# A change to a kernel

A Trainium2 kernel in raw Bass. Each change is traced through the code before it is run; then its result is given, and at the end why.

## The inputs

From the reference program:

~~~python
D_MODEL = 1024
BATCH = 1
SEQ = 1024
DEPTH = 2
DEC_BATCH = 8
DEC_SEQ = 8
PAST_LEN = 8192
PAGE_SIZE = 128
N_AB_LAYERS = (DEPTH + 1) // 2
N_CD_LAYERS = DEPTH // 2
D_A = D_MODEL // 2
CONV_A = 3
N_HEADS_B = 8
NOPE_DIM = 64
ROPE_DIM = 32
V_DIM = 64
Q_RANK = 384
KV_RANK = 256
ROPE_THETA = 10000.0
Q_BLOCK = 128
D_C = D_MODEL // 2
CONV_C = 31
D_D = D_MODEL // 2
G_D = 8
CHUNK = 128
D_FF = ((8 * D_MODEL // 3 + 255) // 256) * 256
D_IN_AB = 3 * D_A + Q_RANK + KV_RANK + ROPE_DIM
D_MIX_AB = D_A + N_HEADS_B * V_DIM
D_IN_CD = 2 * D_C + 2 * D_D
D_MIX_CD = D_C + D_D
EPS = 1e-6
NEG_INF = -1e30
SCALE_B = (NOPE_DIM + ROPE_DIM) ** -0.5
kernel_name = 'hybrid_shortconv_mla_conformer_gmlp_step'
~~~

The reference program's inputs, by name, type and shape:

~~~text
x_prompt: float32 [1, 1024, 1024]
x_sample: float32 [8, 8, 1024]
cache_ckv: float32 [1, 640, 128, 256]
cache_kpe: float32 [1, 640, 128, 32]
state_conv_a: float32 [1, 8, 2, 512]
state_conv_c: float32 [1, 8, 30, 512]
page_table: int32 [8, 64]
c_prompt: float32 [1, 1024]
c_sample: float32 [8, 1024]
w_mod: float32 [2, 1024, 6144]
b_mod: float32 [2, 6144]
norm_mix_pre: float32 [2, 1024]
norm_mix_post: float32 [2, 1024]
norm_ffn_pre: float32 [2, 1024]
norm_ffn_post: float32 [2, 1024]
w_in_ab: float32 [1, 1024, 2208]
conv_a_w: float32 [1, 3, 512]
q_norm: float32 [1, 384]
w_q_up: float32 [1, 384, 768]
kv_norm: float32 [1, 256]
w_kv_up: float32 [1, 256, 1024]
w_out_ab: float32 [1, 1024, 1024]
w_in_cd: float32 [1, 1024, 2048]
conv_c_w: float32 [1, 31, 512]
conv_c_b: float32 [1, 512]
ln_c_g: float32 [1, 512]
ln_c_b: float32 [1, 512]
ln_v_g: float32 [1, 512]
ln_v_b: float32 [1, 512]
w_spatial: float32 [1, 8, 128, 128]
b_spatial: float32 [1, 8, 128]
w_out_cd: float32 [1, 1024, 1024]
w_ffn_gate: float32 [2, 1024, 2816]
w_ffn_up: float32 [2, 1024, 2816]
w_ffn_down: float32 [2, 2816, 1024]
~~~

## The kernel

This version passes the check below. Parts that the changes do not touch are left out, as marked.

~~~python
from contextlib import ExitStack
import numpy as np
import concourse.bass as bass
from concourse import mybir
ALU = mybir.AluOpType
ACT = mybir.ActivationFunctionType
AX = mybir.AxisListType
F32 = mybir.dt.float32
F32R = mybir.dt.float32r
I32 = mybir.dt.int32
ds = bass.ds
P = 128
D = 1024
KD = D // P
NPR = 1024
NB, NT = 8, 8
NSA = NB * NT
T = NPR + NSA
Q = T // 4
DA = 512
KA = DA // P
NH, NOPE, ROPE, VD = 8, 64, 32, 64
QR, KR = 384, 256
QH = NOPE + ROPE
# ... lines 25 to 34 left out
SCALE = float(QH) ** -0.5
NEG = -1e30
G4 = 4
NPAIR = NB // 2
# ... lines 39 to 47 left out
M_SHM, M_SCM, M_GM, M_SHF, M_SCF, M_GF = 0, 8, 16, 24, 32, 40
NM = 48
# ... lines 50 to 127 left out
        ins = pe.matmul(c.ps[32 * q:32 * q + 32, bank, 0:Q], c.ones[:, 0:32], sq[:, q * Q:(q + 1) * Q],
                        start=start, stop=stop, skip_group_check=True)
# ... lines 130 to 132 left out
        ins = pe.matmul(c.ps[:, bank + q, 0:Q], c.first_rows[32 * q:32 * q + 32, :], packed[32 * q:32 * q + 32, :],
                        start=True, stop=True)
# ... lines 135 to 144 left out
        self.computed, self.emptied, self.passed = sems(nc, cm, "computed", "emptied", "passed")
# ... lines 146 to 151 left out
    def hi(self, act, u, turn, n, m=P):
# ... lines 153 to 155 left out
    def lo(self, pool, u, turn, m=P):
# ... lines 157 to 167 left out
    def products(self, pe, u, turn, n, HS, m=P):
# ... lines 169 to 171 left out
def three_pass(pe, ps, bank, w, HS, K, col, m, k0=0, k1=None):
# ... lines 173 to 184 left out
class Units:
    P1 = 4 * KD
    LAST = 48 * (NGRP - 1)
    SEAM = LAST + 4 * KD
    END = SEAM + 48
# ... lines 190 to 213 left out
def stage_tail(c, HS, l, w_out, spill, nxt, out, ring, split, w_ahead):
    nc = c.nc
    Y = c.Y
# ... lines 217 to 221 left out
    with Stage(nc) as cm:
# ... lines 223 to 230 left out
        sg = tile(nc, cm, "sg", [P, T])
# ... lines 232 to 247 left out
        sig_done, gated, hid_hi, hid_lo, y_set, f_squared, f_taken, turned, o_copied = sems(
            nc, cm, "sig_done", "gated", "hid_hi", "hid_lo", "y_set", "f_squared", "f_taken", "turned", "o_copied")
# ... lines 250 to 265 left out
        def bank(n):
            return c.ps[:, n % NB6, 0:Q]
        def qs(q):
            return slice(q * Q, (q + 1) * Q)
# ... lines 270 to 513 left out
        def _(act):
            def to_hi(t, slot, u, turn, done):
                if done is not None:
                    act.wait_ge(computed, done)
                act.wait_ge(w_in[u], 16 * turn + 16)
                act.activation(slots[slot][:, 0, :], raw[u][:, :], ACT.Copy).then_inc(w_hi, 1)
# ... lines 520 to 581 left out
            def scaled_high(q, k):
# ... lines 583 to 586 left out
                t, bias, scale = h_next[k % 4][:, 0:n], c.mod[:, m + shift + k, 0:1], c.mod[:, m + part + k, 0:1]
# ... lines 588 to 672 left out
            with act.Fori(1, NGRP - 1) as i:
                def sigmoids(f):
# ... lines 675 to 732 left out
            def next_high(k):
                layer, part, shift = nxt
                act.wait_ge(h_made, 32 + 24 + k + 1)
                act.activation(HS[:, 0, k, 3 * Q:NPR], h_next[k % 4][:, 0:QP], ACT.Identity,
                               bias=c.mod[:, NM * layer + shift + k, 0:1]).then_inc(h_hi, 1)
# ... lines 738 to 763 left out
        def _(pool):
            def to_lo(t, slot, u):
                pool.wait_ge(w_hi, t + 1)
                pool.tensor_tensor(slots[slot][:, 1, :], raw[u][:, :], slots[slot][:, 0, :].bitcast(F32), ALU.subtract
                                   ).then_inc(w_lo, 1)
# ... lines 769 to 839 left out
        def _(dve):
# ... lines 841 to 879 left out
            def fold(p, q):
                j = 4 * p + q
                dve.wait_ge(x_acc, 4 * j + 3)
                dve.tensor_tensor(x_sum[:, 0:Q], x_sum[:, 0:Q], x_sum[:, Q:2 * Q], ALU.add).then_inc(x_acc, 1)
# ... lines 884 to 1020 left out
            def finish(d, q):
                n = U.close(d, q)
                dve.wait_ge(computed, n + 1)
                dve.tensor_tensor(Y[:, d, qs(q)], Y[:, d, qs(q)], bank(n), ALU.add).then_inc(y_set, 1)
                dve.wait_ge(y_set, 8 * q + d + 1)
                dve.sem_inc(freed_dve, 1)
# ... lines 1027 to 1116 left out
MW = 512
# ... lines 1118 to 1123 left out
        ins = pe.matmul(c.ps[CP * kk:CP * kk + CP, bank, :], c.cpad[:, k0 + kk, :], panel[:, kk, :], start=start, stop=stop,
                        skip_group_check=True)
# ... lines 1126 to 1128 left out
def stage_begin(c, X, spill, x_spilled):
    nc = c.nc
    with Stage(nc) as cm:
# ... lines 1132 to 1144 left out
        square = panel[3][:, 0:D // MW, :].rearrange("p k n -> p (k n)")
# ... lines 1146 to 1175 left out
        def _(sp):
# ... lines 1177 to 1199 left out
        def _(pool):
# ... lines 1201 to 1208 left out
        def _(act):
# ... lines 1210 to 1243 left out
        def _(pe):
# ... lines 1245 to 1299 left out
        def _(dve):
# ... lines 1301 to 1347 left out
FRONT = ([("cq", s) for s in range(3)] + [("ckv", s) for s in range(2)] + [("kpe", 0)]
         + [("gi", 0), ("xa", 0), ("gi", 1), ("xa", 1), ("go", 0), ("gi", 2), ("xa", 2), ("go", 1), ("gi", 3), ("xa", 3),
            ("go", 2), ("go", 3)])
def front_column(t):
    kind, s = FRONT[t]
# ... lines 1353 to 1355 left out
def stage_front(c, HS, ya, cq, ckv, kq, tab, ctok, spill, x_spilled):
# ... lines 1357 to 1360 left out
    NFT = len(FRONT)
    NSL, NBK = 4, 5
    N = 4 * NFT
    NTL = NPR // P + 1
    units = [(t, q) for q in range(4) for t in range(NSL)] + [(t, q) for t in range(NSL, NFT) for q in range(4)]
    at = {u: n for n, u in enumerate(units)}
    by_act = [FRONT[t][0] not in ("xa", "go") for t, q in units]
    freed_count = [sum(b == by_act[n] for b in by_act[:n + 1]) for n in range(N)]
# ... lines 1369 to 1377 left out
    with Stage(nc) as cm:
# ... lines 1379 to 1384 left out
        last_t = tile(nc, cm, "z_last_t", [18, DA])
# ... lines 1386 to 1401 left out
        (p_half, p_copied, p_turned, p_summed, p_set, conv_step, last_set, last_turned, last_out, stored) = sems(
            nc, cm, "p_half", "p_copied", "p_turned", "p_summed", "p_set", "conv_step", "last_set", "last_turned",
            "last_out", "stored")
        block = cm.enter_context(nc.Block())
        def qs(q):
            return slice(q * Q, (q + 1) * Q)
        def bank(n):
            return c.ps[:, n % NBK, 0:Q]
        def wait_free(eng, n):
            eng.wait_ge(freed_act if by_act[n] else freed_dve, freed_count[n])
# ... lines 1412 to 1417 left out
        def _(sp):
# ... lines 1419 to 1461 left out
        def _(pe):
# ... lines 1463 to 1535 left out
        def _(act):
# ... lines 1537 to 1539 left out
            def high(q, k):
                n = Q if q < 3 else QP
                act.wait_ge(h_made, 8 * q + k + 1)
                t, bias, scale = hr[k % 4][:, 0:n], c.mod[:, M_SHM + k, 0:1], c.mod[:, M_SCM + k, 0:1]
                act.activation(HS[:, 0, k, q * Q:q * Q + n], t, ACT.Identity, bias=bias, scale=scale)
                act.activation(t, t, ACT.Identity, bias=bias, scale=scale).then_inc(h_hi, 1)
            def to_hi(t):
                if t >= 4:
                    act.wait_ge(computed, hi_after[t] + 1)
                act.wait_ge(w_in[t % 2], 16 * (t // 2 - 1) + 16)
                act.activation(w[t % NSL][:, 0, :], raw[t % 2][:, :], ACT.Copy).then_inc(w_hi, 1)
            def empty(n):
                t, q = units[n]
                kind, s = FRONT[t]
                act.wait_ge(computed, n + 1)
                if kind in ("cq", "ckv"):
                    width = QR if kind == "cq" else KR
                    if s == 0:
                        dst = ss[kind == "ckv"][:, qs(q)]
                    else:
# ... lines 1560 to 1564 left out
                        dst = sq[m % 2]
                    act.activation(dst, bank(n), ACT.Square, scale=width ** -0.5).then_inc(squared, 1)
                    dst = (cq if kind == "cq" else ckv)[:, s, qs(q)]
# ... lines 1568 to 1586 left out
            def copy_tokens(t):
# ... lines 1588 to 1591 left out
                dst = ct[t % 2][:, :] if t < NTL - 1 else ctok[:, :]
# ... lines 1593 to 1620 left out
        def _(pool):
# ... lines 1622 to 1626 left out
            def to_lo(t):
                pool.wait_ge(w_hi, t - 1)
                pool.tensor_tensor(w[t % NSL][:, 1, :], raw[t % 2][:, :], w[t % NSL][:, 0, :].bitcast(F32), ALU.subtract
                                   ).then_inc(w_lo, 1)
            def add(n):
# ... lines 1632 to 1636 left out
                acc = ss[t == 4][:, qs(q)]
# ... lines 1638 to 1651 left out
        def _(dve):
# ... lines 1653 to 1680 left out
            def invert(j):
                r = ss[j // 4][:, qs(j % 4)]
                dve.wait_ge(rooted, j + 1)
                dve.reciprocal(r, r).then_inc(inverse, 1)
# ... lines 1685 to 1698 left out
            def conv(j):
                step = Link(dve, conv_step, STEPS * j)
                yj = ya[:, j, :]
                def tap(n):
                    m = R_CA + KA * n + j
                    return c.par[:, 1, m:m + 1]
# ... lines 1705 to 1718 left out
            def empty(n):
                t, q = units[n]
                kind, s = FRONT[t]
# ... lines 1722 to 1775 left out
def stage_attention(c, cq, ckv, kq, tab, yb, qlat, qpe):
    nc = c.nc
    NQ = NPR // P
    NU = NH * NQ
    NP2 = NU // 2
    with Stage(nc) as cm:
# ... lines 1782 to 1812 left out
        def _(sp):
# ... lines 1814 to 1820 left out
        def _(pe):
# ... lines 1822 to 1914 left out
        def _(act):
# ... lines 1916 to 1954 left out
        def _(dve):
# ... lines 1956 to 1992 left out
            def invert(u):
                s = st[u % 4]
                dve.wait_ge(exped, u + 1)
                dve.reciprocal(s[:, 3:4], s[:, 2:3]).then_inc(inverted, 1)
# ... lines 1997 to 2007 left out
        def _(pool):
# ... lines 2009 to 2015 left out
            for r in range(4):
                pool.tensor_copy(qpe[32 * r:32 * r + 32, :, :, :],
                                 qa[64:96, :, NPR:T].rearrange("p h (b t) -> p b h t", b=NB)).then_inc(qpe_set, 1)
# ... lines 2019 to 2024 left out
def stage_paged(c, ckv, kq, ctok, qlat, qpe, yb, ring, w_next):
# ... lines 2026 to 2031 left out
    with Stage(nc) as cm:
# ... lines 2033 to 2042 left out
        acc = tile(nc, cm, "acc_all", [P, NPAIR, KR])
# ... lines 2044 to 2050 left out
        w_hi, w_lo = sems(nc, cm, "w_hi", "w_lo")
# ... lines 2052 to 2070 left out
        def _(sp):
# ... lines 2072 to 2074 left out
        def _(pool):
            for g in range(G):
                if g - NPB - 2 in AHEAD:
                    t = AHEAD.index(g - NPB - 2)
                    pool.wait_ge(w_hi, t + 1)
                    pool.tensor_tensor(ring[1][:, t, 1, :], ring[0][t][:, :], ring[1][:, t, 0, :].bitcast(F32), ALU.subtract
                                       ).then_inc(w_lo, 1)
# ... lines 2082 to 2098 left out
        def _(pe):
# ... lines 2100 to 2123 left out
            def scores(g):
# ... lines 2125 to 2137 left out
                for j in range(2):
                    for r in range(2):
                        rows = slice(64 * r, 64 * r + 64)
# ... lines 2141 to 2206 left out
        def _(act):
            def copy_t(g):
# ... lines 2209 to 2214 left out
                act.activation(kT[u][:, :, :].rearrange("p e n -> p (e n)"), KT_, ACT.Copy).then_inc(ct_act, 1)
            def copy_p(g):
# ... lines 2217 to 2220 left out
                act.activation(pt[u][:, :], PT_, ACT.Copy).then_inc(pt_set, 1)
# ... lines 2222 to 2231 left out
            for i in range(NPAIR):
                act.activation(own_p[:, i, :], own[:, i * NSA:(i + 1) * NSA], ACT.Exp, bias=own_b[:, i:i + 1],
                               scale=SCALE, accum_out=ls[:, i:i + 1]).then_inc(own_exped, 1)
            act.wait_ge(own_turned, 1)
            act.activation(own_pt[:, :, :].rearrange("p i r -> p (i r)"), ownT, ACT.Copy).then_inc(own_copied, 1)
            copy_t(0)
            copy_t(1)
            for g in range(G):
# ... lines 2240 to 2243 left out
                if g in AHEAD:
                    t = AHEAD.index(g)
                    act.wait_ge(w_in[t], 16)
                    act.activation(ring[1][:, t, 0, :], ring[0][t][:, :], ACT.Copy).then_inc(w_hi, 1)
        @block.vector
        def _(dve):
# ... lines 2250 to 2255 left out
            def maxes(g):
# ... lines 2257 to 2263 left out
                dve.tensor_scalar(mx[u][:, 1:2], mx[u][:, 0:1], -SCALE, None, ALU.mult).then_inc(biased, 1)
# ... lines 2265 to 2309 left out
                                      c.ps[:, 5 + k, :].rearrange("p (b h t) -> p h b t", b=NB, h=NH))
            ins.then_inc(o_copied, 1)
            dve.wait_ge(y_made, 1)
            for e in range(2):
                dve.tensor_copy(yb[64 * e:64 * e + 64, :, NPR:T],
                                c.ps[64 * e:64 * e + 64, e, 0:4 * NSA].rearrange("p (k t) -> p k t", k=4)
# ... lines 2316 to 2321 stand in the diff
TOKENS = [NTL - 1] + list(range(NTL - 1))
# ... lines 2323 to 2331 stand in the diff
    w_d = c.w_in_cd[0]
# ... lines 2333 to 2373 stand in the diff
    with Stage(nc) as cm:
        vn = tile(nc, cm, "v_tok", [P, NTL, DA])
        wmT = tile(nc, cm, "w_sp_t", [P, GD, P])
        wms = tile(nc, cm, "w_sp_s", [NSA, GD, NSA])
        bias = tile(nc, cm, "b_sp", [P, KA, P])
        zl = tile(nc, cm, "glu_3", [P, T])
        pacc = [tile(nc, cm, f"conv_part{u}", [P, T]) for u in range(2)]
        prod = [tile(nc, cm, f"tap_product{u}", [P, T]) for u in range(2)]
        zs = tile(nc, cm, "glu_hist_s", [P, NB, H0 + NT])
        last = tile(nc, cm, "glu_last", [P, KA, H0 + NSA])
        last_t = tile(nc, cm, "glu_last_t", [H0 + NSA, DA])
        stats = tile(nc, cm, "stats", [P, NTL, 6])
        mv = tile(nc, cm, "mean_var", [P, NTL, 2])
        rstd, nmr = mv[:, :, 1], mv[:, :, 0]
        Y = c.Y
        z = [Y[:, KA + j, :] for j in range(3)] + [zl[:, :]]
        gb = Y[0:NSA, KD - 1, 0:2 * DA].rearrange("p (a d) -> p a d", a=2)
# ... lines 2391 to 2397 stand in the diff
            nc, cm, "w_hi", "w_lo", "computed", "freed_act", "freed_dve", "conv_step", "prod_made", "pool_added", "y_set",
            "zs_set", "last_set", "windowed", "s_reduced", "sp_in", "w_turned", "w_masked", "rep_made", "rep_set",
            "bias_set")
        (v_stats, v_aggr, v_root, v_inv, v_norm, vs_step, stored, v_stored, last_turned, last_out, y_stored, cleared) = sems(
            nc, cm, "v_stats", "v_aggr", "v_root", "v_inv", "v_norm", "vs_step", "stored", "v_stored", "last_turned",
            "last_out", "y_stored", "cleared")
        (ln_added, ln_meant, centred, squared, ln_folded, ln_var, ln_root, ln_inv, ln_scaled, sig_done, shifted, yc_set, c_hi,
         c_lo, d_hi, d_lo) = sems(
# ... lines 2406 to 2408 left out
        def qs(q):
            return slice(q * Q, (q + 1) * Q)
        def four(ap):
            return ap.rearrange("p (k n) -> p k n", k=KA)
        def bank(n):
            return c.ps[:, n % NBK, :]
        def wait_free(eng, n):
            eng.wait_ge(freed_act if by_act[n] else freed_dve, freed_count[n])
        def z_ready(eng, j, q=3):
            eng.wait_ge(freed_dve, freed_count[at["a", j, q]])
# ... lines 2419 to 2433 stand in the diff
                if t >= 2:
                    sp.wait_ge(w_lo, t - 1)
                if t < len(CD_TILES):
                    kind, j = CD_TILES[t]
                    src = w_cols(w_d, CD_COLUMN[kind] + j * P)
                else:
                    src = w_cols(w_next, (t - len(CD_TILES)) * P)
# ... lines 2441 to 2450 left out
            sp.dma_start(c.new_c_s[0, :, 0:H0 - NT, :], c.state_conv_c[0, :, NT:H0, :]).then_inc(stored, 16)
# ... lines 2452 to 2457 left out
            sp.wait_ge(last_out, 1)
            sp.dma_start(c.new_c_p[0, 0], last_t[0:H0, :]).then_inc(stored, 16)
            for b in range(NB):
                sp.dma_start(c.new_c_s[0, b, H0 - NT:H0, :], last_t[H0 + b * NT:H0 + (b + 1) * NT, :]).then_inc(stored, 16)
# ... lines 2462 to 2466 left out
        def _(pe):
            def weights(slot, half, k):
                return wall[:, slot, half, k * P:(k + 1) * P]
            def columns(n):
                kind, j, q = CD_UNITS[n]
                t = CD_TILES.index((kind, j))
                pe.wait_ge(w_lo, t + 1)
# ... lines 2474 to 2477 left out
                ins.then_inc(computed, 1)
            def tokens(n):
                t = CD_UNITS[n][1]
                r = rows[t]
                pe.wait_ge(w_lo, 3 * KA)
# ... lines 2483 to 2487 left out
                ins.then_inc(computed, 1)
            def spatial(n):
                t = CD_UNITS[n][1]
                r = rows[t]
                pe.wait_ge(v_norm, TOKENS.index(t) + 1)
# ... lines 2493 to 2499 left out
                ins.then_inc(computed, 1)
            def turn_spatial(h):
                pe.wait_ge(sp_in, 16 * (GD + 3))
                if h:
                    pe.wait_ge(w_masked, 1)
                for g in range(4):
                    ins = pe.transpose(c.ps[:, 5, g * P:(g + 1) * P], wn[:, 4 * h + g, :], c.ident)
                ins.then_inc(w_turned, 1)
# ... lines 2508 to 2511 left out
            def row_sums():
                pe.wait_ge(rep_set, 1)
                for g in range(GD):
                    e = VD * (g % 2)
                    ins = pe.matmul(c.ps[e:e + VD, 5, (g // 2) * P:(g // 2 + 1) * P], c.ones[:, 0:VD], wmT[:, g, :],
                                    start=True, stop=True)
                ins.then_inc(rep_made, 1)
            def turn_last():
                pe.wait_ge(last_set, KA)
                pe.wait_ge(bias_set, KA)
# ... lines 2522 to 2557 stand in the diff
                        spatial(n)
                    else:
                        columns(n)
        @block.scalar
        def _(act):
            def to_hi(t):
                if t >= 4:
                    act.wait_ge(computed, hi_after[t] + 1)
# ... lines 2566 to 2584 stand in the diff
                    act.wait_ge(windowed, CONVC * j)
                act.activation(zs[:, :, 0:H0], c.stc[:, j, :].rearrange("p (b k) -> p b k", k=H0), ACT.Copy)
                act.activation(zs[:, :, H0:H0 + NT], samples(z[j]), ACT.Copy).then_inc(zs_set, 1)
                act.activation(last[:, j, :], z[j][:, NPR - H0:T], ACT.Copy).then_inc(last_set, 1)
            def window_tap(m):
                j, k = m // CONVC, m % CONVC
                if k == 0:
                    act.wait_ge(zs_set, j + 1)
                    if j >= 1:
                        act.wait_ge(s_reduced, j)
# ... lines 2595 to 2597 left out
            def gate(n):
                _, j, q = CD_UNITS[n]
                act.wait_ge(computed, n + 1)
                act.activation(z[j][:, qs(q)], bank(n)[:, 0:Q], ACT.Sigmoid).then_inc(freed_act, 1)
            def root(i):
# ... lines 2603 to 2605 left out
                act.activation(rstd[0:r, t:t + 1], rstd[0:r, t:t + 1], ACT.Sqrt, bias=c.eps[0:r, 0:1]).then_inc(v_root, 1)
            def normalise(i):
                t = TOKENS[i]
                r = rows[t]
                act.wait_ge(v_inv, 2 * i + 2)
                if t in (0, 1):
                    act.wait_ge(w_turned, 2)
                if 4 <= t < 8:
                    act.wait_ge(s_reduced, KA)
                act.activation(vn[0:r, t, :], bank(NV + i)[0:r], ACT.Identity, bias=nmr[0:r, t:t + 1],
# ... lines 2616 to 2649 stand in the diff
                if n == 2:
                    to_hi(2)
                    to_hi(3)
                for j in range(KA):
                    if n == 8 * j + 8:
                        history(j)
                kind = CD_UNITS[n][0]
                if kind == "g":
                    gate(n)
                for m in range(products_by(n - 1), products_by(n)):
                    product(m)
                    if kind == "v" and m == products_by(n - 1):
                        if n > NV:
                            normalise(n - NV - 1)
                        root(n - NV)
                for m in range(windows_by(n - 1), windows_by(n)):
                    window_tap(m)
# ... lines 2667 to 2696 stand in the diff
            def to_lo(t):
                pool.wait_ge(w_hi, t + 1)
# ... lines 2699 to 2756 stand in the diff
                j, d, h = steps[m]
                if j == 0:
                    z_ready(dve, 0, 2 * h + 1)
                    if d >= 1:
                        dve.wait_ge(conv_step, m)
                else:
                    if d == 0:
# ... lines 2764 to 2770 stand in the diff
                if d == 0:
                    cb = c.par[:, 1, R_CB + j:R_CB + j + 1]
                    ins = dve.tensor_scalar(acc, src, tap(j, d), cb, ALU.mult, ALU.add)
                else:
                    ins = dve.scalar_tensor_tensor(out=acc, in0=src, scalar=tap(j, d), in1=acc, op0=ALU.mult, op1=ALU.add)
# ... lines 2776 to 2784 stand in the diff
                dve.tensor_reduce(y, window, AX.X, ALU.add).then_inc(s_reduced, 1)
            def stat(i):
                t = TOKENS[i]
                r = rows[t]
                dve.wait_ge(computed, NV + i + 1)
                dve.bn_stats(stats[0:r, t, :], bank(NV + i)[0:r]).then_inc(v_stats, 1)
                dve.wait_ge(v_stats, i + 1)
                dve.bn_aggr(mv[0:r, t, :], stats[0:r, t, :]).then_inc(v_aggr, 1)
            def invert(i):
                t = TOKENS[i]
                r = rows[t]
                dve.wait_ge(v_root, i + 1)
                dve.reciprocal(rstd[0:r, t:t + 1], rstd[0:r, t:t + 1]).then_inc(v_inv, 1)
                dve.wait_ge(v_inv, 2 * i + 1)
                dve.tensor_scalar(nmr[0:r, t:t + 1], nmr[0:r, t:t + 1], rstd[0:r, t:t + 1], -1.0, ALU.mult, ALU.mult
                                  ).then_inc(v_inv, 1)
# ... lines 2801 to 2806 left out
            def mask(h):
                dve.wait_ge(w_turned, h + 1)
                for g in range(4):
                    ins = dve.tensor_tensor(wmT[:, 4 * h + g, :], c.ps[:, 5, g * P:(g + 1) * P], c.tril, ALU.mult)
                ins.then_inc(w_masked, 1)
# ... lines 2812 to 2824 left out
            def spatial(n):
                t = CD_UNITS[n][1]
                dve.wait_ge(computed, n + 1)
                if n == NS:
                    dve.wait_ge(y_set, 3)
# ... lines 2830 to 2843 left out
                ins.then_inc(freed_dve, 1)
            def take_a(n):
                _, j, q = CD_UNITS[n]
                dve.wait_ge(computed, n + 1)
                dve.wait_ge(freed_act, freed_count[at["g", j, q]])
                dve.tensor_tensor(z[j][:, qs(q)], bank(n)[:, 0:Q], z[j][:, qs(q)], ALU.mult).then_inc(freed_dve, 1)
            def take_u(n):
                _, s, q = CD_UNITS[n]
# ... lines 2852 to 2891 stand in the diff
                        invert(n - NV - 1)
                    if n == NV + 3:
                        sample_rows()
                    stat(n - NV)
                if n == NS:
# ... lines 2897 to 2909 stand in the diff
                    gated(GATED[n])
                if kind == "u":
                    take_u(n)
                if n in LOW_D:
# ... lines 2914 to 2919 stand in the diff
    spill = nc.dram_tensor("x_spill", (P, KD, T), F32).ap()
    with ExitStack() as cm:
        c.ps = cm.enter_context(nc.psum_tensor("ps", [P, 8, 512], F32))
        c.cst = tile(nc, cm, "cst", [P, NC])
        c.ones = tile(nc, cm, "ones", [P, P])
        c.eps = tile(nc, cm, "eps", [P, 1])
# ... lines 2926 to 2931 left out
        c.Y = tile(nc, cm, "Y", [P, KD, T])
# ... lines 2933 to 2940 left out
        c.fold = c.cst[0:18, C_FOLD:C_FOLD + 9]
# ... lines 2942 to 2945 left out
        with ExitStack() as sc:
# ... lines 2947 to 2949 left out
            with ExitStack() as fr:
# ... lines 2951 to 2957 left out
                HS = tile(nc, fr, "HS_in", [P, 2, KD, T], F32R, side="right")
# ... lines 2959 to 2967 left out
        HS = tile(nc, cm, "HS", [P, 2, KD, T], F32R, side="right")
# ... lines 2969 to 3017 left out
~~~

## The check

Each version is built for the chip and then run in the instruction-level simulator with its race detector on. The run must end, and the outputs must be finite and agree with the reference within bounds. A version can fail by a data race, a semaphore race, a deadlock, NaN or inf, wrong values, a read of memory that it has not written, or a refusal by the build. The simulator fills memory that was never written with NaN and refuses most reads of bytes that still belong to an earlier tile. The race detector takes semaphore waits and drains, with what follows from them, as order. Queue order serves between TensorE's matmuls and transposes, except in the row-tile case below; on another engine it does not order a compute instruction's write after an earlier compute instruction's read, whatever the distance. It also counts as data races, when nothing orders them, two engines on one PSUM bank and 32-partition quadrant, reads included; two matmuls from different row tiles of one tiling mode into one bank and quadrant; and two Pool instructions in which different Q7 cores both read or both write the same 16 partitions, the cores being counted from each operand's start partition. A wait on an engine's compute instruction covers its earlier compute instructions. Most reads of SBUF or PSUM bytes last written under another tensor's name are refused, padding included.

## Change 1, to the kernel above

~~~diff
--- before.py
+++ after.py
@@ -2316,6 +2316,7 @@
                                 ).then_inc(y_copied, 1)
 CD_SLOT = (0, 3, 2, 1)
 CD_AHEAD = 5
+CD_ORDER = (2, 3, 0, 1)
 CD_TILES = [(kind, j) for j in range(KA) for kind in ("g", "a")] + [("v", s) for s in CD_SLOT] + [("u", s) for s in CD_SLOT]
 CD_COLUMN = {"a": 0, "g": DA, "u": 2 * DA, "v": 3 * DA}
 NTL = NPR // P + 1
@@ -2323,9 +2324,9 @@
 CD_UNITS = ([(kind, 0, q) for q in range(4) for kind in ("g", "a")]
             + [(kind, j, q) for j in range(1, KA) for kind in ("g", "a") for q in range(4)]
             + [("v", t, 0) for t in TOKENS] + [("s", t, 0) for t in TOKENS]
-            + [("u", s, q) for q in range(4) for s in ((0, 3, 2, 1) if q < 3 else (0, 1, 3, 2))])
+            + [("u", s, q) for q in CD_ORDER for s in ((0, 3, 2, 1) if q != CD_ORDER[3] else (0, 1, 3, 2))])
 CD_AT = {u: n for n, u in enumerate(CD_UNITS)}
-TAPS_P = (8, 10, 13, 16)
+TAPS_P = (10, 12, 12, 13)
 TAPS_V = tuple(CONVC - n for n in TAPS_P)
 def stage_cd(c, HS, ring, w_next):
     nc = c.nc
@@ -2333,41 +2334,54 @@
     H0 = CONVC - 1
     NBK = 5
     N = len(CD_UNITS)
-    NV, NU = CD_AT["v", TOKENS[0], 0], CD_AT["u", 0, 0]
+    NV, NU = CD_AT["v", TOKENS[0], 0], CD_AT["u", 0, CD_ORDER[0]]
     NS = CD_AT["s", TOKENS[0], 0]
     at = CD_AT
     by_act = [u[0] in ("g", "v") for u in CD_UNITS]
     freed_count = [sum(b == by_act[n] for b in by_act[:n + 1]) for n in range(N)]
     HALF = NPR // 2
     steps = [(0, d, h) for h in range(2) for d in range(TAPS_V[0])]
-    steps += [(j, d, h) for j in range(1, KA) for d in range(TAPS_V[j]) for h in range(2)]
-    products = [(j, i) for j in range(KA) for i in range(TAPS_P[j])]
+    steps += [(j, d, h) for j in (1, 2) for d in range(TAPS_V[j]) for h in range(2)]
+    steps += [(3, d, h) for h in (1, 0) for d in range(TAPS_V[3])]
+    products = [(0, i, h) for h in (0, 1) for i in range(TAPS_P[0])]
+    products += [(j, i, None) for j in (1, 2) for i in range(TAPS_P[j])]
+    products += [(3, i, h) for h in (1, 0) for i in range(TAPS_P[3])]
     steps_of = [2 * sum(TAPS_V[:j]) for j in range(KA + 1)]
-    adds_of = [sum(TAPS_P[:j]) - j for j in range(KA + 1)]
+    steps_mid = steps_of[3] + TAPS_V[3]
+    adds_before = [sum(i > 0 for _, i, _ in products[:m]) for m in range(len(products) + 1)]
+    adds_mid = adds_before[len(products) - TAPS_P[3]]
+    adds_all = adds_before[-1]
     raw, wall = ring
     rows = {t: P if t < NTL - 1 else NSA for t in range(NTL)}
     def last_use(t):
         kind, j = CD_TILES[t]
-        return NS - 1 if kind == "v" else at[kind, j, 3]
+        return NS - 1 if kind == "v" else at[kind, j, CD_ORDER[3] if kind == "u" else 3]
     hi_after = {t: last_use(t - 4) for t in range(4, len(CD_TILES) + 1)}
     hi_after[len(CD_TILES) + 1] = last_use(len(CD_TILES) - 1)
     hi_slot = {t: hi_after[t] if t < 12 else NS for t in range(4, len(CD_TILES))}
     def slot(t):
         return CD_SLOT[t % 4] if t < len(CD_TILES) else t - len(CD_TILES)
-    def last_u(q):
-        return NU + KA * q + KA - 1
+    def last_u(i):
+        return NU + KA * i + KA - 1
     def steps_by(n):
         if n < 16:
             return max(0, min(steps_of[1], 4 * (n - 3)))
         if n < NV:
-            return min(steps_of[2], steps_of[1] + 4 * (n - 15)) + max(0, 3 * (n - 25))
-        return min(steps_of[4], steps_of[2] + 18 + 16 * (n - NV + 1) // 3)
+            return steps_of[1] + 59 * (n - 15) // 16
+        return min(steps_of[4], steps_of[1] + 59 + 53 * (n - NV + 1) // 9)
     def products_by(n):
         if n < 16:
-            return max(0, n - 7)
+            return max(0, min(20, 2 * (n - 4)))
         if n < NV:
-            return n - 7
-        return min(len(products), NV - 8 + (24 * (n - NV + 1) + 8) // 9)
+            return 20 + 17 * (n - 15) // 16
+        k = n - NV + 1
+        return 37 + 7 * k // 3 if k <= 3 else min(len(products), 44 + 26 * (k - 3) // 6)
+    def adds_of(j):
+        return adds_before[products.index((j, 0, None if j in (1, 2) else j // 3))]
+    def piece(m):
+        j, i, h = products[m]
+        d = TAPS_V[j] + i
+        return d, HALF if h == 1 else d, HALF if h == 0 else NPR
     def windows_by(n):
         j = min(KA - 1, n // 8 - 1)
         return CONVC * j + min(CONVC, (8 if j == KA - 1 else 6) * (n - 8 * j - 7)) if n >= 8 else 0
@@ -2391,7 +2405,7 @@
         vs = Y[0:NSA, KD - 1, 0:DA]
         wn = vn[:, 0:2, :].rearrange("p t (g s) -> p (t g) s", s=P)
         window = vn[:, 4:8, :].rearrange("p t d -> p (t d)")[:, 0:NSA * CONVC].rearrange("p (b t k) -> p b t k", b=NB, t=NT)
-        ysum = prod[0]
+        ysum = pacc[0]
         w_in = sems(nc, cm, "w_in0", "w_in1")
         (w_hi, w_lo, computed, freed_act, freed_dve, conv_step, prod_made, pool_added, y_set, zs_set, last_set, windowed,
          s_reduced, sp_in, w_turned, w_masked, rep_made, rep_set, bias_set) = sems(
@@ -2419,15 +2433,16 @@
         def tap(j, d):
             m = KA * (H0 - d) + j
             return c.par[:, 2, m:m + 1]
-        MEAN = {NU + 2 + 2 * q: q for q in range(4)}
-        VAR = {NU + 4 + 2 * q: q for q in range(4)}
-        SCALE = {NU + n: q for q, n in enumerate((5, 7, 12, 13))}
-        GATED = {NU + n: q for q, n in enumerate((9, 11, 15))}
-        LOW_D = {NU + n: q for q, n in enumerate((6, 13, 15))}
-        squares = [pacc[0][:, :], pacc[1][:, :], zl[:, :], pacc[0][:, :]]
+        MEAN = {NS: 0, NS + 4: 1, NU + 1: 2, NU + 3: 3}
+        VAR = {NS + 7: 0, NU: 1, NU + 5: 2, NU + 7: 3}
+        CENTRE = {NS: 0, NS + 4: 1, NU + 2: 2, NU + 4: 3}
+        SCALE = {NU + 1: 0, NU + 3: 1, NU + 7: 2, NU + 9: 3}
+        GATED = {NU + 5: 0, NU + 8: 1, NU + 12: 2}
+        LOW_D = {NU + 6: 0, NU + 10: 1, NU + 14: 2}
+        squares = [prod[0][:, :], pacc[1][:, :], zl[:, :], prod[0][:, :]]
         sigmoids = [vn[:, :, :].rearrange("p t d -> p (t d)")[:, q * T:(q + 1) * T] for q in range(4)]
-        END = N + 3
-        TURN_AT = 16
+        TURN = {16: 0, 21: 1}
+        REPEAT_AT, ROW_SUMS_AT, LAST_AT, LAST_OUT_AT = 26, 30, NV + 4, NV + 6
         @block.sync
         def _(sp):
             def load(t):
@@ -2522,36 +2537,63 @@
                 for k in range(KA):
                     ins = pe.transpose(c.ps[0:H0 + NSA, 5, k * P:(k + 1) * P], last[:, k, :], c.ident)
                 ins.then_inc(last_turned, 1)
-            def mean(q):
-                pe.wait_ge(ln_added, q + 3)
-                if q == 0:
+            def token_half(n, half):
+                t = CD_UNITS[n][1]
+                r = rows[t]
+                for k in range(KD):
+                    for i, (a, e) in enumerate(((0, 0), (1, 0), (0, 1))):
+                        ins = pe.matmul(bank(n)[0:r, half * 2 * P:(half + 1) * 2 * P].rearrange("p (s n) -> p s n", s=2),
+                                        HS[:, e, k, t * P:t * P + r], wall[:, 2 * half:2 * half + 2, a, k * P:(k + 1) * P],
+                                        start=(k == 0 and i == 0), stop=(k == KD - 1 and i == 2))
+                return ins
+            def first_tokens():
+                wait_free(pe, NV - NBK)
+                wait_free(pe, NV + 1 - NBK)
+                pe.wait_ge(w_lo, 3 * KA - 1)
+                token_half(NV, 1)
+                token_half(NV + 1, 1)
+                pe.wait_ge(w_lo, 3 * KA)
+                token_half(NV, 0).then_inc(computed, 1)
+                token_half(NV + 1, 0).then_inc(computed, 1)
+            def mean(i):
+                q = CD_ORDER[i]
+                pe.wait_ge(ln_added, 2 if q >= 2 else 4)
+                pe.wait_ge(y_set, 4 if q >= 2 else 5)
+                if q == 3:
+                    pe.wait_ge(s_reduced, KA)
+                if i == 0:
                     pe.wait_ge(last_out, 1)
                 else:
-                    pe.wait_ge(centred, q)
-                pe.matmul(c.ps[:, 5, 0:Q], c.ones[:, :], ysum[:, qs(q)], start=True, stop=True).then_inc(ln_meant, 1)
-            def variance(q):
-                pe.wait_ge(ln_folded, 2 * q + 2)
-                if q >= 2:
-                    pe.wait_ge(ln_root, q - 1)
-                pe.matmul(c.ps[:, 6 + q % 2, 0:Q], c.ones[:, :], squares[q][:, 0:Q], start=True, stop=True).then_inc(ln_var, 1)
+                    pe.wait_ge(centred, i)
+                pe.matmul(c.ps[:, 5, 0:Q], c.ones[:, :], ysum[:, qs(q)], start=True, stop=False)
+                pe.matmul(c.ps[:, 5, 0:Q], c.ones[:, :], Y[:, 3, qs(q)], start=False, stop=True).then_inc(ln_meant, 1)
+            def variance(i):
+                pe.wait_ge(ln_folded, 2 * i + 2)
+                if i < 2:
+                    pe.wait_ge(y_set, 4 + i)
+                else:
+                    pe.wait_ge(ln_root, i - 1)
+                pe.matmul(c.ps[:, 7 - i % 2, 0:Q], c.ones[:, :], squares[i][:, 0:Q], start=True, stop=True).then_inc(ln_var, 1)
             pe.sem_inc(computed, CD_AHEAD)
-            for n in range(CD_AHEAD, END):
-                if n in (TURN_AT, TURN_AT + 3):
-                    turn_spatial((n - TURN_AT) // 3)
-                if n == TURN_AT + 6:
+            for n in range(CD_AHEAD, N):
+                if n in TURN:
+                    turn_spatial(TURN[n])
+                if n == REPEAT_AT:
                     repeat_rows()
-                if n == TURN_AT + 9:
+                if n == ROW_SUMS_AT:
                     row_sums()
-                if n == NS:
+                if n == LAST_AT:
                     turn_last()
                 if n in MEAN:
                     mean(MEAN[n])
                 if n in VAR:
                     variance(VAR[n])
-                if n < N:
+                kind = CD_UNITS[n][0]
+                if n == NV:
+                    first_tokens()
+                elif n != NV + 1:
                     if n >= NBK:
                         wait_free(pe, n - NBK)
-                    kind = CD_UNITS[n][0]
                     if kind == "v":
                         tokens(n)
                     elif kind == "s":
@@ -2566,19 +2608,19 @@
                 act.wait_ge(w_in[t % 2], 16 * (t // 2))
                 act.activation(wall[:, slot(t), 0, :], raw[t % 2][:, :], ACT.Copy).then_inc(w_hi, 1)
             def product(m):
-                j, i = products[m]
-                d = TAPS_V[j] + i
-                z_ready(act, j)
+                j, i, h = products[m]
+                d, lo, hi = piece(m)
+                z_ready(act, j, 1 if j == 0 and h == 0 else 3)
                 if i == 0:
                     if j >= 2:
                         act.wait_ge(y_set, j - 1)
                     dst = pacc[j % 2]
                 else:
-                    a = adds_of[j] + i - 1
+                    a = adds_before[m]
                     if a >= 2:
                         act.wait_ge(pool_added, a - 1)
                     dst = prod[a % 2]
-                act.activation(dst[:, d:NPR], z[j][:, 0:NPR - d], ACT.Copy, scale=tap(j, d)).then_inc(prod_made, 1)
+                act.activation(dst[:, lo:hi], z[j][:, lo - d:hi - d], ACT.Copy, scale=tap(j, d)).then_inc(prod_made, 1)
             def history(j):
                 z_ready(act, j)
                 if j >= 1:
@@ -2616,34 +2658,41 @@
                                scale=rstd[0:r, t:t + 1]).then_inc(v_norm, 1)
                 act.wait_ge(v_norm, i + 1)
                 act.sem_inc(freed_act, 1)
-            def square(q):
-                act.wait_ge(centred, q + 1)
-                if q == 3:
+            def square(i):
+                act.wait_ge(centred, i + 1)
+                if i == 0:
+                    act.wait_ge(pool_added, adds_all)
+                if i == 1:
+                    act.wait_ge(y_set, 5)
+                if i == 3:
                     act.wait_ge(ln_var, 1)
-                act.activation(four(squares[q]), Y[:, 0:KA, qs(q)], ACT.Square).then_inc(squared, 1)
-            def ln_sqrt(q):
-                act.wait_ge(ln_var, q + 1)
-                act.activation(prod[1][:, qs(q)], c.ps[:, 6 + q % 2, 0:Q], ACT.Sqrt, bias=c.eps[:, 0:1], scale=1.0 / DA
+                act.activation(four(squares[i]), Y[:, 0:KA, qs(CD_ORDER[i])], ACT.Square).then_inc(squared, 1)
+            def ln_sqrt(i):
+                act.wait_ge(ln_var, i + 1)
+                act.activation(prod[1][:, qs(i)], c.ps[:, 7 - i % 2, 0:Q], ACT.Sqrt, bias=c.eps[:, 0:1], scale=1.0 / DA
                                ).then_inc(ln_root, 1)
-            def silu(q):
-                act.wait_ge(ln_scaled, q + 1)
+            def silu(i):
+                q = CD_ORDER[i]
+                act.wait_ge(ln_scaled, i + 1)
                 act.wait_ge(computed, NU)
-                sg = four(sigmoids[q])
+                sg = four(sigmoids[i])
                 for k in range(KA):
                     g, b = c.par[:, 1, R_LG + k:R_LG + k + 1], c.par[:, 1, R_LB + k:R_LB + k + 1]
                     act.activation(sg[:, k, :], Y[:, k, qs(q)], ACT.Sigmoid, bias=b, scale=g).then_inc(sig_done, 1)
                 for k in range(KA):
                     g, b = c.par[:, 1, R_LG + k:R_LG + k + 1], c.par[:, 1, R_LB + k:R_LB + k + 1]
                     if k == 0:
-                        act.wait_ge(sig_done, KA * q + KA)
+                        act.wait_ge(sig_done, KA * i + KA)
                     act.activation(Y[:, k, qs(q)], Y[:, k, qs(q)], ACT.Identity, bias=b, scale=g).then_inc(shifted, 1)
-            def high_d(q):
-                act.wait_ge(computed, last_u(q) + 1)
-                act.wait_ge(freed_dve, freed_count[last_u(q)])
+            def high_d(i):
+                q = CD_ORDER[i]
+                act.wait_ge(computed, last_u(i) + 1)
+                act.wait_ge(freed_dve, freed_count[last_u(i)])
                 act.activation(HS[:, 0, KA:KD, qs(q)], Y[:, KA:KD, qs(q)], ACT.Copy).then_inc(d_hi, 1)
-            def high_c(q):
-                act.wait_ge(computed, last_u(q) + 1)
-                act.wait_ge(yc_set, q + 1)
+            def high_c(i):
+                q = CD_ORDER[i]
+                act.wait_ge(computed, last_u(i) + 1)
+                act.wait_ge(yc_set, i + 1)
                 act.activation(HS[:, 0, 0:KA, qs(q)], Y[:, 0:KA, qs(q)], ACT.Copy).then_inc(c_hi, 1)
             act.sem_inc(w_hi, 2)
             for n in range(NU):
@@ -2667,30 +2716,33 @@
                 if n == NS:
                     to_hi(12)
                     normalise(NTL - 1)
-                for t in range(4, len(CD_TILES)):
-                    if hi_slot[t] == n and t != 12:
+                for t in range(4, 12):
+                    if hi_slot[t] == n:
                         to_hi(t)
+            to_hi(13)
             square(0)
+            square(1)
+            to_hi(14)
+            to_hi(15)
             ln_sqrt(0)
-            square(1)
+            ln_sqrt(1)
+            silu(0)
+            square(2)
             high_d(0)
-            ln_sqrt(1)
-            square(2)
-            silu(0)
+            silu(1)
             square(3)
-            silu(1)
+            high_c(0)
             ln_sqrt(2)
             ln_sqrt(3)
             high_d(1)
-            high_c(0)
+            high_c(1)
+            silu(2)
             high_d(2)
-            silu(2)
             to_hi(len(CD_TILES))
-            high_c(1)
             silu(3)
+            high_c(2)
             to_hi(len(CD_TILES) + 1)
             high_d(3)
-            high_c(2)
             high_c(3)
         @block.gpsimd
         def _(pool):
@@ -2699,58 +2751,62 @@
                 pool.tensor_tensor(wall[:, slot(t), 1, :], raw[t % 2][:, :], wall[:, slot(t), 0, :].bitcast(F32), ALU.subtract
                                    ).then_inc(w_lo, 1)
             def add(m):
-                j, i = products[m]
+                j, i, _ = products[m]
                 if i == 0:
                     return
-                d, a = TAPS_V[j] + i, adds_of[j] + i - 1
+                _, lo, hi = piece(m)
+                a = adds_before[m]
                 pool.wait_ge(prod_made, m + 1)
                 if a >= 1:
                     pool.wait_ge(pool_added, a)
-                acc = pacc[j % 2][:, d:NPR]
-                pool.tensor_tensor(acc, acc, prod[a % 2][:, d:NPR], ALU.add).then_inc(pool_added, 1)
+                acc = pacc[j % 2][:, lo:hi]
+                pool.tensor_tensor(acc, acc, prod[a % 2][:, lo:hi], ALU.add).then_inc(pool_added, 1)
             def fold(q):
                 pool.wait_ge(squared, q + 1)
                 s = squares[q]
                 pool.tensor_tensor(s[:, 0:2 * Q], s[:, 0:2 * Q], s[:, 2 * Q:4 * Q], ALU.add).then_inc(ln_folded, 1)
                 pool.wait_ge(ln_folded, 2 * q + 1)
                 pool.tensor_tensor(s[:, 0:Q], s[:, 0:Q], s[:, Q:2 * Q], ALU.add).then_inc(ln_folded, 1)
-            def low_c(q):
-                pool.wait_ge(c_hi, q + 1)
+            def low_c(i):
+                q = CD_ORDER[i]
+                pool.wait_ge(c_hi, i + 1)
                 pool.tensor_tensor(HS[:, 1, 0:KA, qs(q)], Y[:, 0:KA, qs(q)], HS[:, 0, 0:KA, qs(q)].bitcast(F32), ALU.subtract
                                    ).then_inc(c_lo, 1)
             for u in range(2):
                 pool.memset(pacc[u][:, 0:TAPS_V[u]], 0.0).then_inc(cleared, 1)
-            def sum_three():
-                pool.wait_ge(pool_added, adds_of[KA])
-                pool.wait_ge(s_reduced, KA)
-                pool.wait_ge(y_set, 2)
-                pool.tensor_tensor(ysum[:, :], Y[:, 0, :], Y[:, 1, :], ALU.add).then_inc(ln_added, 1)
-                pool.wait_ge(ln_added, 1)
+            def sum_three(h):
+                e = slice(HALF, T) if h else slice(0, HALF)
                 pool.wait_ge(y_set, 3)
-                pool.tensor_tensor(ysum[:, :], ysum[:, :], Y[:, 2, :], ALU.add).then_inc(ln_added, 1)
+                pool.wait_ge(s_reduced, 3)
+                pool.tensor_tensor(ysum[:, e], Y[:, 0, e], Y[:, 1, e], ALU.add).then_inc(ln_added, 1)
+                pool.wait_ge(ln_added, 1 if h else 3)
+                pool.tensor_tensor(ysum[:, e], ysum[:, e], Y[:, 2, e], ALU.add).then_inc(ln_added, 1)
             pool.sem_inc(w_lo, 2)
             to_lo(2)
-            to_lo(3)
-            for n in range(NU):
+            for n in range(NS):
                 for m in range(products_by(n - 1), products_by(n)):
                     add(m)
-                for t in range(4, len(CD_TILES)):
+                if n == 6:
+                    to_lo(3)
+                for t in range(4, 12):
                     if hi_slot[t] == n:
                         to_lo(t)
-                        if t == 13:
-                            sum_three()
-            pool.wait_ge(ln_added, 2)
-            pool.wait_ge(y_set, 4)
-            for q in range(4):
-                pool.tensor_tensor(ysum[:, qs(q)], ysum[:, qs(q)], Y[:, 3, qs(q)], ALU.add).then_inc(ln_added, 1)
-            for q in range(4):
-                fold(q)
+                if n == NV + 5:
+                    sum_three(1)
+            sum_three(0)
+            to_lo(12)
+            to_lo(13)
+            fold(0)
+            fold(1)
+            to_lo(14)
+            to_lo(15)
+            fold(2)
+            fold(3)
             low_c(0)
             low_c(1)
             to_lo(len(CD_TILES))
             to_lo(len(CD_TILES) + 1)
             low_c(2)
-            low_c(3)
         @block.vector
         def _(dve):
             def step(m):
@@ -2764,7 +2820,7 @@
                         z_ready(dve, j)
                         dve.wait_ge(y_set, j)
                     else:
-                        dve.wait_ge(conv_step, m - 1)
+                        dve.wait_ge(conv_step, m if j == 3 else m - 1)
                 o0 = d if h == 0 else 0
                 acc = c.ps[:, 6 + h, o0:HALF]
                 src = z[j][:, h * HALF + o0 - d:(h + 1) * HALF - d]
@@ -2776,9 +2832,14 @@
                 ins.then_inc(conv_step, 1)
             def finish(j):
                 dve.wait_ge(conv_step, steps_of[j + 1])
-                dve.wait_ge(pool_added, adds_of[j + 1])
+                dve.wait_ge(pool_added, adds_of(j + 1))
                 dve.tensor_tensor(Y[:, j, 0:NPR].rearrange("p (h n) -> p h n", h=2), c.ps[:, 6:8, :],
                                   pacc[j % 2][:, 0:NPR].rearrange("p (h n) -> p h n", h=2), ALU.add).then_inc(y_set, 1)
+            def finish_half(h):
+                e = slice(h * HALF, (h + 1) * HALF)
+                dve.wait_ge(conv_step, steps_mid if h else steps_of[4])
+                dve.wait_ge(pool_added, adds_mid if h else adds_all)
+                dve.tensor_tensor(Y[:, 3, e], c.ps[:, 6 + h, :], pacc[1][:, e], ALU.add).then_inc(y_set, 1)
             def reduce(j):
                 dve.wait_ge(windowed, CONVC * j + CONVC)
                 y = samples(Y[:, j, :])
@@ -2852,40 +2913,51 @@
                 dve.wait_ge(computed, n + 1)
                 dve.wait_ge(freed_dve, freed_count[NU - 1])
                 dve.tensor_tensor(Y[:, KA + s, qs(q)], bank(n)[:, 0:Q], Y[:, KA + s, qs(q)], ALU.mult).then_inc(freed_dve, 1)
-            def centre(q):
-                dve.wait_ge(ln_meant, q + 1)
+            def centre(i):
+                q = CD_ORDER[i]
+                dve.wait_ge(ln_meant, i + 1)
                 m = c.ps[:, 5, 0:Q].unsqueeze(1).broadcast_to([P, KA, Q])
                 dve.scalar_tensor_tensor(out=Y[:, 0:KA, qs(q)], in0=m, scalar=-1.0 / DA, in1=Y[:, 0:KA, qs(q)],
                                          op0=ALU.mult, op1=ALU.add).then_inc(centred, 1)
-            def scale(q):
-                r = prod[1][:, qs(q)]
-                dve.wait_ge(ln_root, q + 1)
+            def scale(i):
+                q = CD_ORDER[i]
+                r = prod[1][:, qs(i)]
+                dve.wait_ge(ln_root, i + 1)
                 dve.reciprocal(r, r).then_inc(ln_inv, 1)
-                dve.wait_ge(ln_inv, q + 1)
-                dve.wait_ge(squared, q + 1)
+                dve.wait_ge(ln_inv, i + 1)
+                dve.wait_ge(squared, i + 1)
                 dve.tensor_tensor(Y[:, 0:KA, qs(q)], Y[:, 0:KA, qs(q)], r.unsqueeze(1).broadcast_to([P, KA, Q]), ALU.mult
                                   ).then_inc(ln_scaled, 1)
-            def gated(q):
-                dve.wait_ge(shifted, KA * q + KA)
-                dve.tensor_tensor(Y[:, 0:KA, qs(q)], Y[:, 0:KA, qs(q)], four(sigmoids[q]), ALU.mult).then_inc(yc_set, 1)
-            def low_d(q):
-                dve.wait_ge(d_hi, q + 1)
+            def gated(i):
+                q = CD_ORDER[i]
+                dve.wait_ge(shifted, KA * i + KA)
+                dve.tensor_tensor(Y[:, 0:KA, qs(q)], Y[:, 0:KA, qs(q)], four(sigmoids[i]), ALU.mult).then_inc(yc_set, 1)
+            def low_d(i):
+                q = CD_ORDER[i]
+                dve.wait_ge(d_hi, i + 1)
                 dve.tensor_tensor(HS[:, 1, KA:KD, qs(q)], Y[:, KA:KD, qs(q)], HS[:, 0, KA:KD, qs(q)].bitcast(F32), ALU.subtract
                                   ).then_inc(d_lo, 1)
+            def low_c(i):
+                q = CD_ORDER[i]
+                dve.wait_ge(c_hi, i + 1)
+                dve.tensor_tensor(HS[:, 1, 0:KA, qs(q)], Y[:, 0:KA, qs(q)], HS[:, 0, 0:KA, qs(q)].bitcast(F32), ALU.subtract
+                                  ).then_inc(d_lo, 1)
             for n in range(N):
-                if n in (TURN_AT, TURN_AT + 3):
-                    mask((n - TURN_AT) // 3)
-                if n == TURN_AT + 6:
+                if n in TURN:
+                    mask(TURN[n])
+                if n == REPEAT_AT:
                     set_rows()
-                if n == TURN_AT + 9:
+                if n == ROW_SUMS_AT:
                     row_bias()
                 for j in range(KA):
-                    if n == 8 * j + (14 if j < KA - 1 else 13):
+                    if n == (8 * j + 14 if j < KA - 1 else NV + 4):
                         reduce(j)
                 for m in range(steps_by(n - 1), steps_by(n)):
                     step(m)
-                    if m + 1 in steps_of:
+                    if m + 1 in steps_of[1:4]:
                         finish(steps_of.index(m + 1) - 1)
+                    if m + 1 == steps_mid:
+                        finish_half(1)
                 kind = CD_UNITS[n][0]
                 if kind == "v":
                     if n > NV:
@@ -2897,13 +2969,15 @@
                     invert(NTL - 1)
                 if kind == "a":
                     take_a(n)
+                if n == LAST_OUT_AT:
+                    dve.wait_ge(last_turned, 1)
+                    dve.tensor_copy(last_t[:, :], c.ps[0:H0 + NSA, 5, 0:DA]).then_inc(last_out, 1)
+                if n in CENTRE:
+                    centre(CENTRE[n])
                 if kind == "s":
                     spatial(n)
-                if n == NU - 1:
-                    dve.wait_ge(last_turned, 1)
-                    dve.tensor_copy(last_t[:, :], c.ps[0:H0 + NSA, 5, 0:DA]).then_inc(last_out, 1)
-                if n in MEAN:
-                    centre(MEAN[n])
+                if n == NS + 6:
+                    finish_half(0)
                 if n in SCALE:
                     scale(SCALE[n])
                 if n in GATED:
@@ -2914,6 +2988,7 @@
                     low_d(LOW_D[n])
             gated(3)
             low_d(3)
+            low_c(3)
 def build(nc, a, o):
     c = Core(nc, a, o)
     c.n_phys = a["cache_ckv"].shape[1]
~~~

### Trace

1. Hunks in order.
   - CD_ORDER is added; u units run in quarter order 2, 3, 0, 1; TAPS_P becomes (10, 12, 12, 13).
   - `steps`, `products`, `steps_by`, `products_by`, `adds_before`, `adds_of` and `piece` are rewritten; channels 0 and 3 split by half.
   - `ysum` moves to `pacc[0]`; `squares` use `prod[0]`, `pacc[1]`, `zl`; schedule tables change.
   - PE: `token_half`/`first_tokens`; `mean` accumulates two matmuls in bank 5; `variance` uses bank 7 - i % 2.
   - ACT: `product` by piece; LayerNorm order; `to_hi` placement.
   - Pool: `add` by piece; `sum_three` by half; `to_lo` moves; one `low_c` leaves.
   - DVE: `finish` uses `adds_of(j + 1)`; `finish_half` is new; `low_c(3)` and `last_out` move.

2. Sizes. Units: 8 + 24 = 32, so NV = 32; nine v units give NS = 41; nine s units give NU = 50; N = 66. With 31 taps, TAPS_V = (21, 19, 19, 18), `steps_of` = [0, 42, 80, 118, 154], `steps_mid` = 136. Products number 20 + 12 + 12 + 26 = 70. Adds before each channel are 0, 18, 29, 40; `adds_mid` = 52 and `adds_all` = 64. `adds_of(3)` finds (3, 0, 1) at index 44, giving 40. The counts are consistent.

3. Are the zeroed prefixes still enough? Pool clears `pacc[0][:, 0:21]` and `pacc[1][:, 0:19]`. Channel 2 starts writing at 19 and channel 3 at 18, so columns below those remain zero. Half pieces are [d, 512) and [512, 1024), which cover the rest. This closes on `pool.memset(pacc[u][:, 0:TAPS_V[u]], 0.0)`.

4. Does `prod[a % 2]` get overwritten early? For a >= 2, ACT waits `pool_added` >= a - 1, so add a - 2, the earlier reader of that buffer, is complete. Pool waits `prod_made` >= m + 1, and products with i = 0 also count. This closes.

5. Schedule, early part. `products_by` reaches 20 at n = 14, when `steps_by` crosses 42 (4 × 11 = 44). `finish(0)` needs 18 adds, through product 19, which ACT issues at n = 14 with no DVE dependence on a later point. `finish(1)` falls at n = 26 (42 + 59 × 11 // 16 = 82) and needs product 31. `products_by(26)` = 31 and `products_by(27)` = 32, so DVE at 26 waits for ACT at 27. Can ACT get there? `gate(27)` needs unit 27 on PE, whose bank needs unit 22, already freed by DVE. The window taps of channel 2 need `s_reduced` 2, made at DVE n = 22. Nothing printed closes a loop here.

6. Schedule in the v units, `finish(2)`. `steps_by(33)` = 101 + 106 // 9 = 112 and `steps_by(34)` = 101 + 159 // 9 = 118. DVE at n = 34 therefore issues steps 112 to 117, and at m + 1 = 118 calls `finish(2)`. That executes `dve.wait_ge(pool_added, adds_of(j + 1))`, a wait for 40. Add 40 belongs to product 43, (2, 11, None), and Pool's `add(43)` waits `prod_made` >= 44.

7. When does ACT issue product 43? `products_by(33)` = 37 + 14 // 3 = 41, and `products_by(34)` = 37 + 21 // 3 = 44. ACT at n = 34 handles m = 41, 42, 43. After `product(41)`, the line `if kind == "v" and m == products_by(n - 1):` is true, so `normalise(n - NV - 1)` = `normalise(1)` comes before products 42 and 43. It begins with `act.wait_ge(v_inv, 2 * i + 2)`, a wait for 4.

8. Who raises `v_inv` to 4? `invert(i)` gives two increments, and its own `dve.wait_ge(v_inv, 2 * i + 1)` fits exactly two per call. `invert(0)` runs at DVE n = 33, leaving 2. `invert(1)` is called at n = 34 under `if kind == "v": if n > NV: invert(n - NV - 1)`, below the step loop. It therefore stands behind `finish(2)` in the DVE queue.

9. The cycle is then: DVE `finish(2)` waits on Pool add 40; Pool waits on ACT product 43; ACT is held at `normalise(1)` by `v_inv` >= 4; the missing increments are in DVE `invert(1)`, behind `finish(2)`. The Trainium skill (PSUM page) calls the ScalarE, VectorE and GpSimd queues strict FIFO, so neither engine can pass its wait. Is there an escape in another increment? `prod_made` is raised in `product`, `pool_added` in `add`, and `v_inv` in `invert`; no other printed line raises any of them.

10. Did the old numbers hold the same loop? Old `steps_of[3]` = 124, and old `steps_by` gives 106 + 16 = 122 at n = 34 and 106 + 21 = 127 at n = 35, so `finish(2)` was at n = 35. It needed product 30, with `products_by(33)` = 24 + 56 // 9 = 30, so product 30 was the first product of n = 34, issued before that unit's `normalise`. The old schedule had a unit of slack; the new one puts both limits exactly at n = 34.

11. The same shape repeats at n = 37: `steps_by(37)` = 136 triggers `finish_half(1)`, needing 52 adds through product 56. ACT's range there is 52 to 56, with `normalise(4)` after product 52 waiting on `invert(4)`, which is below `finish_half(1)`. This is a second cycle, met later.

12. Remaining places.
   - `first_tokens`: v tiles 8, 9, 10 use slots 0, 3, 2, so `w_lo` >= 11 covers half 1 and 12 covers slot 1. The second half's `start` clears bits, not data, by the Trainium skill (PSUM page); the finished first half is not accumulated again.
   - `variance(0)` in bank 7 waits `y_set` 4, after `finish_half(1)` read it; `variance(1)` in bank 6 waits 5. Later turns wait `ln_root`.
   - `square(0)` waits `adds_all` before writing `prod[0]`; `square(1)` waits `y_set` 5 before `pacc[1]`; `square(3)` waits `ln_var` 1.
   - `sum_three` waits `y_set` 3 before overwriting `pacc[0]`, which `finish(2)` reads, and `s_reduced` 3 before the sample columns.
   None of these gives an earlier failure.

13. Weighing. The cycle at n = 34 depends only on program order and fixed counts, so it arises on every schedule, ahead of the n = 37 cycle and the LayerNorm work from `sum_three` on. No race was found before it. The forecast is a hang, with DVE in `finish(2)`, Pool before `add(43)` and ACT in `normalise(1)`.

Verdict before the run: it deadlocks (chance of passing: 3 in 100).

### Result

The version deadlocked.

~~~text
DeadlockException: Deadlock detected!
simulate(): machine quiescent with 10 timeline(s) still parked — deadlock:
  Core 0: ACT waits for DVE, DVE waits for PL, PL waits for ACT.
  The program has branches, so an instruction said to be still to come may never run.
  Core 0: ACT is stuck at I-20496 (EventSemaphore, just before kernel.py:2657): v_inv_18527 (Sem125) is 2 and must be >= 4. DVE I-21393 (Reciprocal, kernel.py:2858) would add 1, but comes 1 instruction after I-21391, where DVE is stuck; 15 more instructions would add to it.
  Core 0: DVE is stuck at I-21391 (TensorTensor, kernel.py:2836): pool_added_18512 (Sem110) is 38 and must be >= 40. PL I-20891 (TensorTensor, kernel.py:2763) would add 1, but comes 1 instruction after I-20890, where PL is stuck; 25 more instructions would add to it.
  Core 0: PL is stuck at I-20890 (EventSemaphore, just before kernel.py:2763): prod_made_18511 (Sem109) is 42 and must be >= 43. ACT I-20504 (Activation, kernel.py:2623) would add 1, but comes 5 instructions after I-20496, where ACT is stuck; 27 more instructions would add to it.
  Core 0: PE is stuck at I-19551 (EventSemaphore, just before kernel.py:2500): free
~~~

## Trying a fix

Steps 6 to 9 found this cycle at n = 34: ACT in `normalise(1)` with `v_inv` 2 of 4, DVE in `finish(2)` with `pool_added` 38 of 40, Pool needing `prod_made` 43, one product before step 9's product 43. Step 11's cycle needs the same order.

~~~diff
--- before.py
+++ after.py
@@ -2708,5 +2708,5 @@
                 for m in range(products_by(n - 1), products_by(n)):
                     product(m)
-                    if kind == "v" and m == products_by(n - 1):
+                    if kind == "v" and m == products_by(n) - 1:
                         if n > NV:
                             normalise(n - NV - 1)
~~~

ACT now issues all products of a v unit before `normalise` and `root`. Products 43 and 56 then need only earlier DVE work, so `finish(2)` and `finish_half(1)` can complete. Each v unit has at least two products, so every `normalise` and `root` still runs once. Product waits name only `freed_dve`, `y_set` and `pool_added` counts reached earlier. The LayerNorm orders count out without a loop, but this stretch has not run, so a hidden race is the main risk. Chance of passing: 82 in 100.

The patched version passed the check.

The run confirms that the new order of ACT closes both cycles, at n = 34 and n = 37, and that the LayerNorm order behind them completes; the patched version was not run on a chip. It cures the fault and keeps the whole change. It gives up `normalise` and `root` ahead of a v unit's later products. No run tested any hunk of the change alone.

## Why change 1 failed

The rule is the Trainium skill's, on the PSUM page: ScalarE, VectorE and GpSimdE queues are strict FIFO. In the first kernel `finish(2)` fell at n = 35 and needed product 30, the first that ACT issued in unit 34, before `normalise(1)`. The change put `finish(2)` at n = 34, where it needs products 42 and 43; ACT issued both behind `normalise(1)`, whose wait only `invert(1)` ends, and `invert(1)` stands behind `finish(2)` on DVE. A chip should hang too, since in these queue orders the waits cannot be satisfied; that was not run.

The trace in hindsight. The forecast before the first run was right, and steps 6 to 8 decided it.

Step 9, "Pool waits on ACT product 43", is false: Pool is parked one product earlier, on the index-42 product. Step 13, "Pool before `add(43)`", is one add late if it means the wait of `add(43)`: Pool is parked at the wait of `add(42)`.

The second cycle of step 11 recounts correctly: `steps_by(37)` is 136, ACT's range is 52 to 56, and `normalise(4)` needs `invert(4)`. The first run stopped before it. The patched version does not have it, since ACT issues product 56 before `normalise(4)`. The first run did not reach most of what step 12 checks; the patched version ran through it and passed.

To carry over. When per-unit work is redistributed over in-order engine queues, recount for each blocking wait which unit issues its last producer, and check whether that producer stands behind a wait that, directly or through other engines, can end only after the blocked engine has gone on.
